# A change to a kernel

A Trainium2 kernel in Tile. Each change is traced through the code before it is run; then its result is given, and at the end why.

## The inputs

From the reference program:

~~~python
D_MODEL = 1024
BATCH = 1
SEQ = 2048
DEPTH = 1
DEC_BATCH = 1
DEC_SEQ = 64
PAST_LEN = 4096
CHUNK = 64
D_MIX = D_MODEL
D_DELTA = D_MIX // 2
D_POOL = D_MIX - D_DELTA
N_DHEADS = 4
HEAD_DIM = D_DELTA // N_DHEADS
D_QKV = 3 * D_DELTA
CONV_W = 4
POOL_WINDOWS = (2, 4, 8, 16)
N_POOL_GROUPS = len(POOL_WINDOWS)
POOL_GROUP = D_POOL // N_POOL_GROUPS
POOL_HIST = max(POOL_WINDOWS) - 1
D_IN = D_QKV + D_DELTA + 2 * N_DHEADS + D_POOL
D_FF = -(-8 * D_MODEL // (3 * 256)) * 256
EPS = 1e-6
kernel_name = "hybrid_gdn_pool_stream_step"
_drawn_inputs = setup_inputs
def setup_inputs(seed: int = 0) -> dict:
    key = jax.random.key(seed)
    ks = jax.random.split(key, 24)
    nrm = lambda k, shape, s: jax.random.normal(k, shape, jnp.float32) * s
    dt = jnp.exp(jax.random.uniform(ks[8], (DEPTH, N_DHEADS), jnp.float32, np.log(1e-3), np.log(0.1)))
    return {
        "x_prompt": nrm(ks[0], (BATCH, SEQ, D_MODEL), 1.0),
        "x_sample": nrm(ks[1], (DEC_BATCH, DEC_SEQ, D_MODEL), 1.0),
        "state_conv": nrm(ks[2], (DEPTH, DEC_BATCH, CONV_W - 1, D_QKV), 1.0),
        "state_delta": nrm(ks[3], (DEPTH, DEC_BATCH, N_DHEADS, HEAD_DIM, HEAD_DIM), 0.3),
        "state_pool": nrm(ks[4], (DEPTH, DEC_BATCH, POOL_HIST, D_POOL), 1.0),
        "norm1_w": 1.0 + nrm(ks[5], (DEPTH, D_MODEL), 0.05),
        "w_in": nrm(ks[6], (DEPTH, D_MODEL, D_IN), D_MODEL ** -0.5),
        "conv_w": nrm(ks[7], (DEPTH, CONV_W, D_QKV), CONV_W ** -0.5),
        "a_log": jnp.log(jax.random.uniform(ks[9], (DEPTH, N_DHEADS), jnp.float32, 1.0, 16.0)),
        "dt_bias": dt + jnp.log(-jnp.expm1(-dt)),
        "onorm_w": 1.0 + nrm(ks[10], (DEPTH, HEAD_DIM), 0.05),
        "pool_w": nrm(ks[11], (DEPTH, N_POOL_GROUPS, POOL_GROUP, POOL_GROUP), POOL_GROUP ** -0.5),
        "pool_scale": 1.0 + nrm(ks[12], (DEPTH, D_POOL), 0.1),
        "w_out": nrm(ks[13], (DEPTH, D_MIX, D_MODEL), D_MIX ** -0.5),
        "norm2_w": 1.0 + nrm(ks[14], (DEPTH, D_MODEL), 0.05),
        "w_gate": nrm(ks[15], (DEPTH, D_MODEL, D_FF), D_MODEL ** -0.5),
        "w_up": nrm(ks[16], (DEPTH, D_MODEL, D_FF), D_MODEL ** -0.5),
        "w_down": nrm(ks[17], (DEPTH, D_FF, D_MODEL), D_FF ** -0.5),
        "normf_w": 1.0 + nrm(ks[18], (D_MODEL,), 0.05),
    }
def setup_inputs(seed=0):
    import zlib
    import numpy as np
    out = dict(_drawn_inputs(seed))
    spreads = {}
    factors = {'onorm_w': 2.68}
    for name, (base, spread) in spreads.items():
        noise = np.random.default_rng([zlib.crc32(name.encode()), seed]).standard_normal(out[name].shape)
        drawn = base * np.exp(spread * noise) if base else spread * noise
        out[name] = __import__('jax').numpy.asarray(drawn.astype(out[name].dtype))
    for name, factor in factors.items():
        out[name] = (out[name] * factor).astype(out[name].dtype)
    return out
~~~

## The kernel

This version passes the check below. Parts that the changes do not touch are left out, as marked.

~~~python
import collections
import heapq
from contextlib import ExitStack
import concourse.bass as bass
import concourse.tile as tile
from concourse import mybir
from concourse._compat import with_exitstack
F16 = mybir.dt.float16
BF16 = mybir.dt.bfloat16
F32 = mybir.dt.float32
F32R = mybir.dt.float32r
AF = mybir.ActivationFunctionType
# ... lines 13 to 15 left out
P = 128
D = 1024
KT = D // P
SEQ = 2048
DEC = 64
NTOK = SEQ + DEC
C = 128
NF = 22
EPS = 1e-6
NH = 4
WIN = (2, 4, 8, 16)
HP = 15
PB = (512, 512, 512, 512)
NB = tuple(n + (DEC if j == 0 else 0) for j, n in enumerate(PB))
T0 = tuple(sum(NB[:j]) for j in range(len(NB)))
NBLK = len(PB)
MB = max(NB)
SO = PB[0] + 3
PSO = PB[0] + HP
# ... lines 35 to 38 left out
PX = PB[0] + 2 * HP + DEC
# ... lines 40 to 47 left out
class Machine:
# ... lines 49 to 51 left out
        self.nc, self.ops, self.seen, self.boost, self.n = nc, [], {}, 0, 0
# ... lines 53 to 56 left out
        self.wire = 0.0
# ... lines 58 to 61 left out
    def span(ap):
        size = mybir.dt.size(ap.dtype)
# ... lines 64 to 66 left out
        if ap.space == DRAM:
            W = t.shape[-1]
# ... lines 69 to 72 left out
        W = pat[0][0]
        row, lo = divmod(off, W)
# ... lines 75 to 81 left out
    def note(self, eng, name, args, kw):
# ... lines 83 to 87 left out
        first = "out" if "out" in kw else 0
# ... lines 89 to 110 left out
    def tile(self, name, tag, bufs, early, behind):
        self.tiles[name] = [tag, False, 0, 0.0, early]
        if behind:
            self.slots.setdefault(tag, [])
            self.later[tag] = bufs
        else:
            self.slots.setdefault(tag, [0.0] * bufs)
        self.queue.setdefault(tag, collections.deque()).append(name)
# ... lines 119 to 139 left out
        ps = any(x.space == PSUM for x in ins + [out])
# ... lines 141 to 248 left out
    def pick(self, ready, t):
        others = sorted(x for x in ready if x[2].kind != "r")
        if others:
            first = others[0]
            held = self.last == "r" and len(others) < len(ready) and t < min(x[2].ready + HOLD[x[0] >= 0] for x in others)
            if held:
                first = min(x for x in ready if x[2].kind == "r")
            ready.remove(first)
            heapq.heapify(ready)
            return first[2]
        return heapq.heappop(ready)[2]
    def run(self, op, t):
        op.start = t
        if op.eng == "tensor":
# ... lines 263 to 265 left out
            elif kind == "r":
                if op.ready <= free:
                    op.start = max(op.ready, free - (0.028 if self.last == "h" else 0.081))
                op.occ, op.lat = op.occ + 0.087, op.lat + 0.087
            elif self.last == "h":
                op.occ, op.lat = op.occ + 0.054, op.lat + 0.054
            else:
                op.occ, op.lat = op.occ + 0.02, op.lat + 0.02
            self.at, self.last = op.start, kind
# ... lines 275 to 281 stand in the diff
                other = "gpsimd" if op.eng == "vector" else "vector"
                more = min(max(self.busy[other] - t, 0.0), op.occ)
                op.occ, op.lat = op.occ + more, op.lat + more
                self.busy[op.eng] = t + op.occ
            self.free[op.eng] = t + op.occ
    def done(self, p, q):
        if p.eng == q.eng and p.eng != "sync":
            return p.start + (0.0 if p.eng == "tensor" else p.lat + self.OWN[p.eng] if id(p) in q.reads else p.occ)
# ... lines 290 to 292 left out
class Engine:
    def __init__(self, machine, eng):
        self.machine, self.eng = machine, eng
    def __getattr__(self, name):
        return lambda *args, **kw: self.machine.note(self.eng, name, args, kw)
class Pool:
    def __init__(self, machine, pool, early=False, behind=False):
        self.machine, self.pool, self.early, self.behind = machine, pool, early, behind
    def tile(self, shape, dtype, tag, name=None, bufs=1):
        t = self.pool.tile(shape, dtype, tag=tag, name=name, bufs=bufs)
        self.machine.tile(t.tensor.name, (id(self.pool), tag), bufs, self.early, self.behind)
        return t
@with_exitstack
def hybrid_kernel(ctx, tc, a, o):
    nc = machine = Machine(tc.nc)
    act = nc.scalar.activation
    tt = nc.vector.tensor_tensor
# ... lines 310 to 315 left out
    def mm(out, lhsT, rhs, start, stop, **kw):
        nc.tensor.matmul(out, lhsT, rhs, start=start, stop=stop, **kw)
        n = 1
        for d in out.shape[1:]:
            n *= d
        cost(n, rhs.dtype)
# ... lines 322 to 325 left out
        def __init__(self, gen, after=0.0, hot=False):
# ... lines 327 to 363 left out
    def pool(name, where=ctx, early=False, behind=False, **kw):
        return Pool(machine, where.enter_context(tc.tile_pool(name=name, bufs=1, **kw)), early, behind)
    cpool, wpool, opool = pool("cpool"), pool("wpool"), pool("opool")
# ... lines 367 to 371 left out
    cp1, gp = pool("cp1", p1, True), pool("gp", p1, True)
    x2d = dpool.tile([KT, P, NTOK], F32, tag="x2d", name="x2d")
    wpd = dpool.tile([KT, P, 512], F32, tag="wpd", name="wpd")
    od = dpool.tile([KT, P, PB[-2]], F32, tag="od", name="od")
    wsd = {"win": dpool.tile([21, 2, P, 1024], F32, tag="wnd", name="wnd"),
           "wout": dpool.tile([KT, 2, P, 1024], F32, tag="wod", name="wod")}
    gsd = {nm: dpool.tile([NF, P, 1024], F32, tag=f"g{nm}", name=f"g{nm}") for nm in KEEP}
    hpd = dpool.tile([NB2, 7, 4, P, N2], F32, tag="hpd", name="hpd")
    def psmm(name):
        if banks:
            banks.append(banks.pop(0))
        tag, n = banks[-1] if banks else ("mm", PSM)
        return psp.tile([P, 512], F32, tag=tag, name=name, bufs=n)
    psg = psmm
    def bank(i, name):
# ... lines 387 to 400 stand in the diff
    nc.vector.memset(onec, 1.0)
    qeps = cpool.tile([P, 1], F32, tag="qeps", name="qeps")
# ... lines 403 to 408 stand in the diff
        win = [("win", m) for m in range(21)]
        at = 5 + 4 * OUT_AFTER
        if j < NBLK - 1:
            plan += win[:at] + ([("wout", m) for m in range(KT)] if j else []) + win[at:]
        else:
            plan += win[:9] + win[17:] + win[9:17]
    plan += [("wout", m, i) for i in range(2) for m in range(KT)]
# ... lines 416 to 428 left out
    for op in order:
        if op[0] == "gu":
            plan.append(("gu", op[2]))
        else:
            plan += [("dn", m, *groups[op[2]]) for m in range(KT)] * len(halves(*op[1:])) if plain(*op[1:]) else [
                ("ds", m, *groups[op[2]]) for m in range(KT // 2)]
# ... lines 435 to 438 left out
    def wtiles(nm, second=False):
# ... lines 440 to 446 left out
    def prep():
        key = plan[state["at"]]
        state["at"] += 1
        if key in stored and key[0] != "gu":
            parts = []
            for i in range(2):
                t = wtiles(f"p{i}")[1]()
                nc.sync.dma_start(out=flat(t), in_=wsd[key[0]][key[1], i])
                parts.append(t)
        elif key[0] in ("win", "wout"):
            parts = []
            for i in range(2):
                raw, t = (f() for f in wtiles(f"p{i}"))
                src = a[key[0]][key[1]][:, 512 * i : 512 * i + 512]
                nc.sync.dma_start(out=raw, in_=wpd[key[1]] if key[0] == "wout" and i else src)
                if key == ("win", 0):
                    r3, h3, l3 = (x.rearrange("p (k c) -> p k c", c=P) for x in (raw, t[:, 0], t[:, 1]))
                    nc.gpsimd.memset(l3[:, :, 64:].bitcast(F32), 0.0)
                    nc.scalar.copy(l3[:, :, :64], r3[:, :, :64])
                    nc.scalar.copy(h3[:, :, :64], r3[:, :, :64])
                    tt(h3[:, :, 64:], r3[:, :, 64:], l3[:, :, :64].bitcast(F32), ALU.subtract)
                else:
                    wsplit(t, raw)
                parts.append(t)
            if len(key) == 2:
                due.append((key, [(wsd[key[0]][key[1], i], t) for i, t in enumerate(parts)]))
        elif key[0] == "dn":
            _, m, f0, G = key
            raw, parts = (f() for f in wtiles("d", m % 2 == 0))
            nc.sync.dma_start(out=raw[:, : G * P], in_=a["wd"][m][:, f0 * P : (f0 + G) * P])
            wsplit(parts, raw, G * P, nc.vector)
        elif key[0] == "ds":
            parts = prep_down(*key[1:])
        else:
            parts = prep_strassen(key)
        ready.append((key, parts))
        while due and due[0][0] != key:
            k, done = due.pop(0)
            for dst, t in done:
                nc.sync.dma_start(out=dst, in_=flat(t))
            stored.add(k)
# ... lines 488 to 503 left out
        for nm, src in (("11", "11"), ("S1", "21"), ("22", "22"), ("12", "12")):
            get(nm, src)
        for nm in ("S3", "S2", "S4"):
# ... lines 507 to 512 left out
        for i, nm in enumerate(FW):
# ... lines 514 to 517 left out
    def prep_down(m, f0, G):
# ... lines 519 to 530 left out
        for i, (nms, raw) in enumerate(((("11", "12"), top), (("S3", "S1"), s31), (("S2", "S4"), s24), (("22",), low[:, right]))):
            part = wtiles(f"d{nms[0]}", i % 2 == 1)[1]()
# ... lines 533 to 541 left out
    def weights(*key):
        weights_ahead()
        k, hl = ready.pop(0)
        assert k == key, (k, key)
        return hl
    def dense(ps, w, acts, lo, n, at=lambda k: (k // 4, k % 4), first=True, last=True):
# ... lines 548 to 555 left out
        ps = psg(nm)[:, :N2]
# ... lines 557 to 562 left out
    def split(dst, sl, src):
        nc.scalar.copy(dst[:, 0, sl], src)
        tt(dst[:, 1, sl], src, dst[:, 0, sl].bitcast(F32), ALU.subtract)
    class Block:
        def __init__(self, j):
# ... lines 568 to 570 left out
            self.kept = j == NBLK - 2
            self.nch = self.PB // C
            self.subs = S0 if self.dec else ((0, self.NB),)
            def segs(sample):
                if not self.dec:
                    return [(0, 0, self.PB, 0)]
                cut = S0[1][0]
                return [(0, 0, cut, 0), (1, 0, self.PB - cut, cut), (1, self.PB - cut, DEC, sample)]
            self.segs, self.psegs = segs(SO), segs(PSO)
            self.YW = SO + DEC if self.dec else self.PB
            self.PW = HP + (PSO + DEC if self.dec else self.PB)
    def stream_x(src, nm, t0, tag="xs"):
# ... lines 583 to 587 left out
    def rstd_pe(tag, r, src, subs, pool, ttag, tbufs):
        for lo, n in subs:
            rs = r[:, lo : lo + n]
            ps = psg(f"rp{tag}{lo}")
            for k in range(KT):
                sq = pool.tile([P, n], F32, tag=ttag, name=f"sq{k}{tag}{lo}", bufs=tbufs)
                act(sq[:, :n], src(k, lo, n), AF.Square)
                mm(ps[:, :n], ones, sq[:, :n], start=k == 0, stop=k == KT - 1)
# ... lines 596 to 601 stand in the diff
            for k in range(KT):
                x = src(k, lo, n)
                if k == 0:
                    act(rs, x, AF.Square)
                else:
                    sq = pool.tile([P, n], F32, tag=ttag, name=f"sq{k}{tag}{lo}", bufs=tbufs)
                    act(sq[:, :n], x, AF.Square)
                    eng.tensor_tensor(out=rs, in0=rs, in1=sq[:, :n], op=ALU.add)
# ... lines 610 to 616 stand in the diff
        nc.scalar.copy(four[:, :, 0, sl], src)
        tt(four[:, :, 1, sl], src, four[:, :, 0, sl].bitcast(F32), ALU.subtract)
    from_x0 = lambda k, lo, n: x0[k // 4][:, k % 4, lo : lo + n]
    def norm_stats(B):
        if B.j == 1:
            B.r = wpool.tile([P, 512], F32, tag="xc", name="rn1", bufs=XBUFS["xc"])
        else:
            B.r = cpool.tile([P, TB2], F32, tag="r", name=f"rn{B.j}")
        if B.j == 0:
            for _ in rstd_pe("n1_0", B.r, from_x0, S0, gp, "ext", 4):
                pass
        else:
            Chain(rstd(f"n1_{B.j}", B.r, stream_x(a["xT"], "xa", B.t0), [(0, B.NB)], gp, "ext", 4, nc.gpsimd))
    def norm_apply(B):
        hh = [bp.tile([P, 4, 2, MB], F32R, tag=f"h{i}", name=f"h{i}_{B.j}") for i in range(2)]
        B.h = [(k, hh[k // 4][:, k % 4]) for k in range(KT)]
        src = stream_x(a["xT"], "xb", B.t0)
        machine.boost = BOOST
        for lo, n in S0 if B.j == 0 else [(0, B.NB)]:
            sl = slice(lo, lo + n)
            for k in range(KT):
                w, h = n1w[:, k : k + 1], B.h[k][1]
                if B.j == 0:
                    t = from_x0(k, lo, n)
                    act(h[:, 0, sl], t, AF.Copy, scale=w)
                    stt(h[:, 1, sl], t, w, h[:, 0, sl].bitcast(F32), ALU.mult, ALU.subtract)
                else:
# ... lines 644 to 653 stand in the diff
            lo = B.subs[p][0] + b
            tt(dst, pp[p][:, b : b + n], B.r[:, lo : lo + n], ALU.mult)
        else:
            nc.scalar.copy(dst, pp[p][:, b : b + n])
    def project(B, *ms):
        ws = [weights("win", m) for m in ms]
        out = [[bank("ok"[i], f"pp{m}_{i}") if m == B.j == 0 else psmm(f"pp{B.j}_{m}_{lo}")
                for i, (lo, n) in enumerate(B.subs)] for m in ms]
        for ks in (range(4), range(4, KT)) if len(ms) > 1 else (range(KT),):
            for m, w, pss in zip(ms, ws, out):
# ... lines 664 to 667 left out
        return out if len(ms) > 1 else out[0]
    def one_k(B, m, w, ps, k, sl):
        t, c = B.h[k][1], slice(k % 4 * P, k % 4 * P + P)
        if m:
            for q, (wi, ai) in enumerate(((0, 0), (0, 1), (1, 0))):
                mm(ps, w[:, wi, c], t[:, ai, sl], start=k == 0 and q == 0, stop=k == KT - 1 and q == 2)
        else:
            cross = (ps, w[:, 1, c], t[:, 1, sl], False, False)
            both = (ps, w[:, 0, c], t[:, 0, sl], k == 0, k == KT - 1)
            for x in (both, cross) if k == 0 else (cross, both):
                mm(*x)
    B = Block(0)
# ... lines 680 to 685 left out
    for nm, w in CONSTS:
# ... lines 687 to 694 left out
    schist = names["sconv"].rearrange("p (m t) -> p m t", t=3)
    sphist = names["spool"].rearrange("p (m t) -> p m t", t=HP)
# ... lines 697 to 708 left out
    negm = cp1.tile([P, P], BF16, tag="negm", name="negm")
    nc.vector.tensor_copy(negm, lm_f[:, 7])
    negm2 = cp1.tile([P, P], BF16, tag="negm2", name="negm2")
    nc.vector.tensor_copy(negm2, lm_f[:, 7])
    nc.vector.memset(negm2[:DEC, DEC:], -1e30)
    id16 = cp1.tile([P, P], F16, tag="id16", name="id16")
    nc.vector.tensor_copy(id16, ident)
    idbf = cp1.tile([P, P], BF16, tag="idbf", name="idbf")
    nc.vector.tensor_copy(idbf, ident)
    chist = cp1.tile([P, 12, 3], F32, tag="chist", name="chist")
    nc.vector.memset(chist, 0.0)
    phist = cp1.tile([P, 4, HP], F32, tag="phist", name="phist")
    nc.vector.memset(phist, 0.0)
    Sp = cp1.tile([P, NH, P], F32, tag="Sp", name="Sp")
    nc.vector.memset(Sp, 0.0)
    def bc(t, nch, n):
        return t.unsqueeze(1).to_broadcast([t.shape[0], nch, n])
    fronts = []
    seqs = []
    class Front:
        def __init__(self, tag, B, h, Yqk, Yvz, c0):
            self.tag, self.B, self.h, self.Yqk, self.Yvz, self.c0 = tag, B, h, Yqk, Yvz, c0
            self.off = c0 * C
# ... lines 732 to 734 left out
        def ps(self, name):
            return bank(self.i % NLEV, name)
        def before(self, n, what):
            return lambda: self.i < n or getattr(fronts[self.i - n], what)
        def chunk(self, i, c):
            Y, r = (self.Yqk, i) if i < 2 else (self.Yvz, 0)
            return Y[:, r, self.off + c * C : self.off + (c + 1) * C]
        def e(self, t):
            if self.h is None:
                return self.B.ECs[:, t]
            return self.B.EC[:, self.c0 : self.c0 + 2, 4 * t + self.h]
        def rowmm(self, ps, start):
            G = self.B.Ghl
            if self.h is None:
                for h in range(NH):
                    mm(ps[:, h * DEC : (h + 1) * DEC], selp[:, h, :].to_broadcast([P, P]), G[:, SO : SO + DEC],
                       start=start, stop=start or h == NH - 1)
            else:
                mm(ps[:, : 2 * C], selp[:, self.h, :].to_broadcast([P, P]), G[:, self.off : self.off + 2 * C],
                   start=start, stop=True)
        def negmm(self, ps):
            G = self.B.Ghl
            if self.h is None:
                for h in range(NH):
                    mm(ps[:, h * DEC : (h + 1) * DEC], G[:, SO : SO + P], seln[:, h, :].to_broadcast([P, DEC]),
                       start=False, stop=False)
            else:
# ... lines 762 to 768 stand in the diff
            gt = lambda shape, dt, t, bufs, n="": gp.tile(shape, dt, tag=t, name=f"{t.split('_')[0]}{n}_{tag}", bufs=bufs)
            slot = self.i % NLEV
            lev = lambda dt, t, n="", shape=[P, 2, C], bufs=1: gt(shape, dt, f"{t}_{slot}", bufs, n)
            yield self.before(NOUT, "used")
            kn = self.kn = gt([P, 3, 2], F32, "kn", NOUT + 1)
            ktl = self.ktl = gt([P, 2, P], F32, "ktl", NOUT)
# ... lines 775 to 781 left out
            act(kn[:, 2], kn[:, 2], AF.Ln, bias=epsc)
            act(kn[:, 0], kn[:, 2], AF.Exp, scale=0.5)
            act(kn[:, 1], kn[:, 2], AF.Exp, scale=-1.0)
            tt(kn[:, 1], kn[:, 1], self.e(1), ALU.mult)
            ts(kn[:, 2], kn[:, 1], -1.0, None, ALU.mult)
            yield self.before(NLEV, "levels")
            TV32 = lev(F32, "TV32", "", [P, 2, 2, C])
            gb = self.ps(f"gb_{tag}")
            self.rowmm(gb, True)
            EG = TV32[:, 0]
            act(EG, two(gb), AF.Exp)
            EL = self.EL = gt([P, NH if self.h is None else 2, 1], F32, "EL", NOUT)
            n = DEC if self.h is None else C
# ... lines 795 to 804 stand in the diff
            nc.gpsimd.tensor_tensor(out=U, in0=Gam, in1=bc(ident, 2, C), op=ALU.subtract)
            yield LAT_G
            ps = self.ps(f"gr_{tag}")
            for c in range(2):
                ck = slice(self.off + c * C, self.off + (c + 1) * C)
                mm(ps[:, c * 2 * C : (c + 1) * 2 * C], chunk(1, c), self.Yqk[:, :, ck], start=True, stop=True)
            v = ps.rearrange("p (c t n) -> p c t n", t=2, n=C)
            for c in range(2):
                stt(U[:, c], v[:, c, 1, :], kn[:, 1, c : c + 1], U[:, c], ALU.mult, ALU.mult)
            tt(Gam, v[:, :, 0, :], Gam, ALU.mult)
# ... lines 815 to 817 left out
            for l in range(nlev):
                Um = lev(F16, "Um", l, bufs=2)
                nc.gpsimd.tensor_tensor(out=Um, in0=U, in1=bc(lmask[:, l], 2, C), op=ALU.mult)
                new = TV32 if l == nlev - 1 else lev(F16, f"TV{l % 2}", l, [P, 2, 2, C])
                py = self.ps(f"py{l}_{tag}")
                for c in range(2):
                    mm(py[:, c * C : (c + 1) * C], Um[:, c], id16 if l == 0 else TV[:, 0, c], start=True, stop=True)
                if l == 0:
                    idb = bc(id16, 2, C)
                    tt(new[:, 0], idb, two(py), ALU.subtract)
                    nc.gpsimd.tensor_tensor(out=new[:, 1], in0=idb, in1=Um, op=ALU.subtract)
                else:
                    Yt = lev(F16, "Yt", l)
                    nc.scalar.copy(Yt, two(py))
                    yield LAT_A
                    pt = self.ps(f"pt{l}_{tag}")
                    for c in range(2):
                        mm(pt[:, c * C : (c + 1) * C], TV[:, 1, c], Yt[:, c], start=True, stop=True)
                    for c in range(2):
                        mm(pt[:, (c + 2) * C : (c + 3) * C], Yt[:, c], TV[:, 1, c], start=True, stop=True)
                    tt(new, TV, pt.rearrange("p (t c n) -> p t c n", t=2, n=C), ALU.subtract)
# ... lines 839 to 844 left out
            for c in range(2):
                mm(pf[:, c * C : (c + 1) * C], U[:, c], T[:, c], start=True, stop=True)
            tt(F, F, two(pf), ALU.subtract)
            yield LAT_F
            px = self.ps(f"px0_{tag}")
            for c in range(2):
                mm(px[:, c * C : (c + 1) * C], F[:, c], V[:, c], start=True, stop=True)
            tt(T, V, two(px), ALU.add)
            yield LAT_D
            yield self.before(NX, "used")
            X = self.X = gt([P, 2, C], F32, "X", NX)
            px = self.ps(f"px1_{tag}")
            for c in range(2):
                mm(px[:, c * C : (c + 1) * C], F[:, c], T[:, c], start=True, stop=True)
            tt(X, V, two(px), ALU.add)
            self.levels = True
            ptr2 = self.ps(f"ptv_{tag}")
            vtk = self.vtk = gt([P, 2, P], F32, "vtk", NX)
# ... lines 863 to 868 left out
    class Head:
        def __init__(self, tag, B, h, Yqk, Yvz):
            self.tag, self.B, self.h, self.Yqk, self.Yvz = tag, B, h, Yqk, Yvz
            self.prior, self.done = seqs[-1] if seqs else None, False
            seqs.append(self)
            self.f = [Front(f"{tag}{i}", B, h, Yqk, Yvz, 2 * i) for i in range(1 if h is None else 2)]
            for i, f in enumerate(self.f):
                Chain(f.all(), LAT_SILU + 0.5 * i, True)
            Chain(self.all(), LAT_SILU, True)
        def norm(self, W, po, qsq):
            osq = gp.tile([P, 512], F32, tag="osq", name=f"osq_{self.tag}", bufs=2)
            act(osq[:, :W], po[:, :W], AF.Square)
# ... lines 881 to 887 stand in the diff
            nc.gpsimd.tensor_tensor(out=osq[:, :W], in0=osq[:, :W], in1=self.Yvz[:, 1, :W], op=ALU.mult)
            return osq
        def squares(self, W):
            qsq = gp.tile([P, 512], F32, tag="osq", name=f"qsq_{self.tag}", bufs=2)
            act(qsq[:, :W], self.Yqk[:, 0, :W], AF.Square, scale=P * EPS**0.5)
            return qsq
        def all(self):
            yield lambda: (self.prior is None or self.prior.done) and self.f[0].done
            yield from self.sample() if self.h is None else self.prompt()
            self.done = True
        def prompt(self):
# ... lines 899 to 902 left out
            for f in self.f:
                yield lambda: f.done
                for c in range(2):
                    pk = bank("k", f"pk{c}_{f.tag}")
                    mm(pk[:, :P], f.chunk(1, c), S, start=True, stop=True)
                    rhs = gp.tile([P, P], F32, tag="rhs", name=f"rhs{c}_{f.tag}", bufs=2)
                    stt(rhs, pk[:, :P], f.e(0)[:, c : c + 1], f.vtk[:, c, :], ALU.mult, ALU.subtract)
                    yield LAT_D
                    mm(pk[:, P : 2 * P], f.X[:, c], rhs, start=True, stop=True)
                    vn = gp.tile([P, P], F32, tag="vn", name=f"vn{c}_{f.tag}", bufs=2)
                    act(vn, pk[:, P : 2 * P], AF.Copy, scale=f.kn[:, 2, c : c + 1])
                    yield LAT_D
                    osl = slice((f.c0 + c) * C, (f.c0 + c + 1) * C)
                    mm(pk[:, 2 * P : 3 * P], f.ktl[:, c, :], vn, start=True, stop=True)
                    mm(po[:, osl], S, f.Qd[:, c, :], start=True, stop=False)
                    mm(po[:, osl], vn, f.QKG[:, c], start=False, stop=True)
# ... lines 919 to 921 left out
            osq = yield from self.norm(512, po, qsq)
# ... lines 923 to 927 left out
        def sample(self):
# ... lines 929 to 932 left out
            vnm = gp.tile([P, PX], F32, tag="ext", name=f"vnm_{tag}", bufs=4)[:, :512].rearrange(
                "p (c i n) -> p c i n", i=2, n=P)
# ... lines 935 to 958 left out
            osq = yield from self.norm(2 * C, po, qsq)
            split4(self.B.o4, slice(PB[0], MB), osq[:, : 2 * C].rearrange("p (h n) -> p h n", n=DEC))
    def rows(B, pab):
# ... lines 962 to 984 left out
        for lo, n in chunks:
            nc.vector.tensor_tensor_scan(Rt[0:4, lo : lo + n], ones[0:4, :n], Rt[0:4, lo : lo + n], 0.0,
                                         ALU.mult, ALU.add)
        for c, (lo, n) in enumerate(chunks):
# ... lines 989 to 994 left out
        for c, (lo, n) in enumerate(chunks):
            mm(pc[:n, c * 12 : c * 12 + 12], Rt[:, lo : lo + n], sel12, start=True, stop=True)
        act(EC[:, :nch, :], pc[:, : 12 * nch].rearrange("p (c t) -> p c t", t=12), AF.Exp)
        if B.dec:
            ECs = B.ECs = cp1.tile([P, 3, 2], F32, tag="ECs", name="ECs")
            for i in range(2):
                t = slice(i * DEC, (i + 1) * DEC)
                act(ECs[t], pc[t, 12 * nch : 12 * nch + 12].rearrange("p (t c i) -> p t c i", t=3, i=2)[:, :, :, i], AF.Exp)
            YW += DEC
        nc.vector.tensor_copy(Ghl[0:32, :YW], Rt[0:32, :YW])
        tt(Ghl[32:64, :YW], Rt[0:32, :YW], Ghl[0:32, :YW].bitcast(F32), ALU.subtract)
    stash = [wpool.tile([P, 512], F32, tag="xc", name=f"st{i}", bufs=XBUFS["xc"]).rearrange("p (i n) -> p i n", i=2) for i in range(2)]
    def silu(Yt, nm):
        E = gp.tile([P, SO + P], F32, tag="w2", name=f"E{nm}", bufs=2)[:, : Yt.shape[1]]
        act(E, Yt, AF.Exp, scale=-1.0)
        act(E, E, AF.Ln, bias=onec)
        act(E, E, AF.Exp, scale=-1.0)
        tt(Yt, Yt, E, ALU.mult)
    def head_project(B, h, first=None):
        j = B.j
        if len(heads) >= NY:
            drain(lambda: heads[-NY].done)
        Yqk = gp.tile([P, 2, 512], F32, tag="Yqk", name=f"Yqk{j}_{h}", bufs=NY)
        Yvz = gp.tile([P, 2, 512], F32, tag="Yvz", name=f"Yvz{j}_{h}", bufs=NY)
        Yi = [Yqk[:, 0], Yqk[:, 1], Yvz[:, 0], Yvz[:, 1]]
        hs = slice(h * DEC, (h + 1) * DEC)
        Si = [stash[i // 2][:, i % 2, hs] for i in range(4)]
        for i in range(3):
            m = 4 * i + h
            ext = gp.tile([P, PX], F32, tag="ext", name=f"ext{j}_{m}", bufs=4)
            nc.gpsimd.tensor_copy(ext[:, 0:3], chist[:, m, :])
            if B.dec:
                nc.gpsimd.tensor_copy(ext[:, SO : SO + 3], schist[:, m, :])
            pp = first if first and i == 0 else project(B, 1 + 4 * h + i)
            for p, b, n, dst in B.segs:
# ... lines 1030 to 1036 stand in the diff
                    stt(y, ext[:, lo + t : lo + t + n], convw[:, m, t : t + 1], y, ALU.mult, ALU.add)
        pp = project(B, 4 + 4 * h)
        for p, b, n, dst in B.segs:
            evict(B, Yi[3][:, dst : dst + n] if dst < B.PB else Si[3], pp, p, b, n)
        for i, Yt in enumerate(Yi):
            silu(Yt, f"{i}_{j}_{h}")
        out = [Head(f"p{j}_{h}_", B, h, Yqk, Yvz)]
        if B.dec and h == NH - 1:
# ... lines 1045 to 1048 left out
    def pool_group(B, g, pp):
        j, PW, win = B.j, B.PW, WIN[g]
        pe = gp.tile([P, PX], F32, tag="ext", name=f"pe{j}_{g}", bufs=4)
        nc.gpsimd.tensor_copy(pe[:, 0:HP], phist[:, g, :])
        if B.dec:
            nc.gpsimd.tensor_copy(pe[:, PSO : PSO + HP], sphist[:, g, :])
        for p, b, n, dst in B.psegs:
# ... lines 1056 to 1062 stand in the diff
            lo = 2 * step - 1
            nc.gpsimd.tensor_tensor(out=nx[:, lo:PW], in0=cur[:, lo:PW], in1=cur[:, lo - step : PW - step],
                                    op=ALU.add)
            cur, step = nx, 2 * step
        dd = gp.tile([P, PX], F32, tag="pw", name=f"pd{j}_{g}", bufs=2)
        stt(dd[:, HP:PW], cur[:, HP:PW], 1.0 / win, pe[:, HP:PW], ALU.mult, ALU.subtract)
        if j == 0:
            tt(dd[:, HP : HP + 16], cur[:, HP : HP + 16], pcnt[:, g, :], ALU.mult)
            tt(dd[:, HP : HP + 16], dd[:, HP : HP + 16], pe[:, HP : HP + 16], ALU.subtract)
        yield 8.0
        if B.kept:
            nc.sync.dma_start(out=od[4 + g], in_=dd[:, HP:PW])
            return
        yield lambda: B.o is not None
        for s0, sn, dst in [(0, B.PB, 0)] + ([(B.PB, DEC, PSO)] if B.dec else []):
            split(B.o[4 + g], slice(s0, s0 + sn), dd[:, HP + dst : HP + dst + sn])
    def fold_pool():
        for g in range(4):
            ts(poolw[:, g, :], poolw[:, g, :], psc[:, g : g + 1], None, ALU.mult)
            for i in range(2):
# ... lines 1083 to 1088 left out
                mm(ps, poolw[:, g, :], t, start=True, stop=True)
                nc.scalar.copy(t, ps)
                nc.sync.dma_start(out=wpd[sl, :, g * P : (g + 1) * P].rearrange("m p c -> p m c"), in_=t3)
                yield LAT_APPLY
    def new_o(B, pool=None, tag="op", bufs=2):
        four = [(pool or opool).tile([P, 4, 2, MB], F32R, tag=tag or f"h{k}", name=f"op{k}_{B.j}", bufs=bufs) for k in range(2)]
        B.o, B.o4 = [four[k // 4][:, k % 4] for k in range(KT)], four[0]
    def pools(B):
        for gs in ((0,), (1,), (2,), (3,)) if B.dec else ((0,), (1,), (2, 3)):
            pps = project(B, *(17 + g for g in gs))
            for g, pp in zip(gs, pps if len(gs) > 1 else (pps,)):
# ... lines 1100 to 1113 stand in the diff
                    tt(x, ps[:, :n], x, ALU.add)
                    nc.sync.dma_start(out=x2d[m, :, B.t0 + lo : B.t0 + lo + n], in_=x)
    def stats2(b, pool, tag, tbufs):
        r = cpool.tile([P, TB2], F32, tag="r", name=f"r{b}")
        src = stream_x(x2d, f"xd{b}_", TB2 * b)
        yield from rstd(f"n2_{b}", r, src, SUBS2, pool, tag, tbufs, nc.gpsimd)
# ... lines 1120 to 1129 left out
        for k in range(4):
# ... lines 1131 to 1133 left out
            gt(out=t3, in0=b22, in1=b12, op=ALU.subtract)
# ... lines 1135 to 1138 left out
            gt(out=b12, in0=b12, in1=b11, op=ALU.subtract)
# ... lines 1140 to 1143 left out
            gt(out=t2, in0=b22, in1=b12, op=ALU.subtract)
# ... lines 1145 to 1155 left out
    for j in range(NBLK):
        first = None
        if j:
            pab, first = project(B, 0, 1)
        else:
            pab = project(B, 0)
        machine.boost = HOT_ROWS
        rows(B, pab)
        machine.boost = 0
        blocks.append(B)
        nxt = Block(j + 1) if j + 1 < NBLK else None
        B.heads, B.pools = [], []
# ... lines 1168 to 1187 left out
        if nxt is not None:
            pools(B)
            norm_apply(nxt)
        prev, B = B, (nxt if nxt is not None else B)
    hq = {}
    def load_h(b, names):
        for nm in names:
            for k in range(4):
# ... lines 1196 to 1201 left out
                nc.scalar.copy(t[:, 0], raw)
                (nc.gpsimd if b and k in HPOOL else nc.vector).tensor_tensor(
                    out=t[:, 1], in0=raw, in1=t[:, 0].bitcast(F32), op=ALU.subtract)
# ... lines 1205 to 1208 left out
    machine.boost = BOOST
# ... lines 1210 to 1213 left out
    machine.boost = 0
    out_proj(last_prev)
    stats0.wait()
    hA = [bp.tile([P, 6, 2, N2], F32R, tag=f"h{i}", name=f"hA{i}") for i in range(2)]
    for i in range(12):
        hq.setdefault(FH[i // 4], []).append(hA[i // 6][:, i % 6])
    Chain(load_h(0, FH[:3]))
# ... lines 1221 to 1227 stand in the diff
    p1.close()
    f2 = pool("f2", behind=True)
    wq["pool"] = f2
    banks += [("mm", PSM), ("bk", 1), ("mm", PSM), ("bo", 1), ("mm", PSM)] + [(f"b{i}", 1) for i in range(NLEV)]
    for nm in FH[3:]:
# ... lines 1233 to 1236 left out
    def new_y(b):
        ys = [f2.tile([P, 2, N2], F32, tag=f"y{m}", name=f"y{m}_{b}") for m in range(KT)]
# ... lines 1239 to 1241 left out
    def final_norm(b, ys):
        for i in range(2):
            rf = cpool.tile([P, TB2], F32, tag="r", name=f"rf{b}_{i}")
            src = lambda k, *_: ys[k][:, i]
            yield from rstd(f"nf{b}_{i}_", rf, src, [(0, N2)], f2, "t", TB, nc.gpsimd)
            for k in range(KT):
# ... lines 1248 to 1251 left out
        lo = b * TB2 + i * N2
        stt(y, y, nfw[:, k : k + 1], rf[:, :N2], ALU.mult, ALU.mult)
        nc.sync.dma_start(out=o["yT"][k, :, lo : lo + N2], in_=y)
    def last_norm(b, ys, i, done):
        rf = tmp(f"rf{b}_{i}")
        for k in range(KT):
# ... lines 1258 to 1265 left out
        ps = psg(f"rpnf{b}_{i}")[:, :N2]
        mm(ps, ones, rf, start=True, stop=False)
        mm(ps, ones, sq, start=False, stop=True)
        act(rf, ps, AF.Ln, bias=epsc, scale=1.0 / D)
        act(rf, rf, AF.Exp, scale=-0.5)
# ... lines 1271 to 1277 left out
        machine.boost = HURRY
        what(*args)
        machine.boost = 0
    def by_half(n):
        return [(k, wi, 0) for k in range(n) for wi in (0, 1)] + [(k, 0, 1) for k in range(n)]
    def gate_up(b, f):
# ... lines 1284 to 1286 left out
        def add(ps, nw, nh, first=False):
            for n, (i, wi, ai) in enumerate(by_half(4)):
                mm(ps, w[nw][:, wi, i * P : (i + 1) * P], hq[nh][i][:, ai, :], start=first and n == 0, stop=n == 11,
                   skip_group_check=not first)
# ... lines 1291 to 1337 left out
    def factors(b, f, u, v):
# ... lines 1339 to 1341 left out
        def split(nm, x):
            hi, lo = t[nm]
# ... lines 1344 to 1347 left out
        for nm, x in (("11", u[:, 0]), ("21", v[:, 0]), ("22", v[:, 1])):
# ... lines 1349 to 1353 left out
        for nm, x in (("T1", u[:, 1]), ("T2", t2), ("T3", t3), ("T4", t4)):
            split(nm, x)
        return t
    def down_strassen(b, gi, hs, ys):
        f0, G = groups[gi]
        for m in range(KT // 2):
            w = weights("ds", m, f0, G)
            x, y, z = (psmm(f"d{i}{b}_{gi}_{m}")[:, :N2] for i in "xyz")
            for ps, nw, nh, j, i in ((x, "11", "11", 0, 0), (y, "S1", "T1", 1, 1), (z, "12", "21", 0, 0), (x, "S2", "T2", 0, 1),
                                     (y, "S4", "22", 0, 1), (x, "S3", "T3", 1, 1), (x, "22", "T4", 1, 0)):
                first = nw in ("11", "S1", "12")
# ... lines 1365 to 1381 left out
    for op in order:
        b = op[1]
        if op[0] == "gu":
# ... lines 1385 to 1390 left out
            if b in SDOWN:
                gi = max(g for g, (f0, G) in enumerate(groups) if f0 <= f)
                if plain(b, gi):
                    if f == groups[gi][0] or f == groups[gi][0] + 2:
                        two = opool.tile([P, 2, 2, TB2], F32R, tag="op", name=f"h3l{f}", bufs=2)
                    for i in range(2):
                        split(two[:, f % 2], slice(i * N2, (i + 1) * N2), h3[f][:, i])
                    h3[f] = two[:, f % 2]
# ... lines 1399 to 1413 left out
                    Chain(last_norm(b, ys[b], *which, done))
                down(b, op[2], hs, ys[b], which, done)
            if op[2] == len(groups) - 1 and b + 1 < NB2:
                nxt = Chain(between(b))
# ... lines 1418 to 1429 stand in the diff
LAT_F = 1.2
LAT_TV = 2.0
LAT_G = 4.53
LAT_SILU = 7.08
LAT_STAT = 1.63
LAT_APPLY = 1.69
# ... lines 1436 to 1442 stand in the diff
WAIT_STAT = 8.46
CONSTS = (("ident", 128), ("convw", 48), ("onw", 1), ("psc", 4), ("pcnt", 64), ("poolw", 512), ("sgn", 1),
          ("dtb", 1), ("alog", 1), ("sel12", 12), ("sel", 4), ("sconv", 36), ("spool", 60), ("sdelta", 512))
def _layout(inp):
# ... lines 1447 to 1452 left out
    r["xT"] = xa.T.reshape(KT, P, NTOK)
# ... lines 1454 to 1464 left out
    for h in range(NH):
# ... lines 1466 to 1541 left out
~~~

## The check

Each version is built for the chip and then run in the instruction-level simulator with its race detector on. The run must end, and the outputs must be finite and agree with the reference within bounds. A version can fail by a data race, a semaphore race, a deadlock, NaN or inf, wrong values, a read of memory that it has not written, or a refusal by the build. The simulator fills memory that was never written with NaN and refuses most reads of bytes that still belong to an earlier tile. Tile gives a tile its slot at its first write; tiles of one tag take their slots in the order in which the code first writes them, while other ready work may be reordered; a deadlock over slots is found when the kernel is built. The race detector takes semaphore waits and drains, with what follows from them, as order. Queue order serves between TensorE's matmuls and transposes, except in the row-tile case below; on another engine it does not order a compute instruction's write after an earlier compute instruction's read, whatever the distance. It also counts as data races, when nothing orders them, two engines on one PSUM bank and 32-partition quadrant, reads included; two matmuls from different row tiles of one tiling mode into one bank and quadrant; and two Pool instructions in which different Q7 cores both read or both write the same 16 partitions, the cores being counted from each operand's start partition. A wait on an engine's compute instruction covers its earlier compute instructions. Most reads of SBUF or PSUM bytes last written under another tensor's name are refused, padding included.

## Change 1, to the kernel above

~~~diff
--- before.py
+++ after.py
@@ -275,7 +275,7 @@
             self.free["tensor"] = op.start + op.occ
         elif op.eng == "sync":
             self.free["sync"] = t + op.occ
-            self.wire = max(self.wire, t + op.occ) + op.size / (400e3 if op.size > 300000 else 320e3)
+            self.wire = max(self.wire, t + op.occ) + op.size / (320e3 if op.size < 300000 else 300e3 if op.store else 400e3)
             op.lat = self.wire + 1.35 - t
         else:
             if op.port:
@@ -387,14 +387,15 @@
         return psp.tile([P, 512], F32, tag=f"b{i}", name=name, bufs=1)
     x0 = [opool.tile([P, 4, NB[0]], F32, tag="op", name=f"x0_{i}", bufs=2) for i in range(2)]
     S0 = (0, NB[0] // 2), (NB[0] // 2, NB[0] // 2)
-    for lo, n in S0:
-        for i in range(2):
-            nc.sync.dma_start(out=x0[i][:, :, lo : lo + n],
-                              in_=a["xT"][4 * i : 4 * i + 4, :, lo : lo + n].rearrange("k p t -> p k t"))
     CW = a["consts"].shape[1]
     consts = cp1.tile([P, CW], F32, tag="consts", name="consts")
     ones = cpool.tile([P, P], F32, tag="ones", name="ones")
     nc.vector.memset(ones, 1.0)
+    idle = psmm("idle")
+    for i in range(WARM):
+        mm(idle[:, :P], ones, ones, start=True, stop=True)
+    onesr = cpool.tile([P, P], F32R, tag="onesr", name="onesr")
+    nc.vector.tensor_copy(onesr, ones)
     epsc = cpool.tile([P, 1], F32, tag="epsc", name="epsc")
     nc.vector.memset(epsc, EPS)
     onec = cpool.tile([P, 1], F32, tag="onec", name="onec")
@@ -403,6 +404,10 @@
     nc.vector.memset(qeps, P * EPS * EPS)
     nw = cpool.tile([P, 3 * KT], F32, tag="nw", name="nw")
     nc.sync.dma_start(out=nw, in_=a["nw"])
+    for lo, n in S0:
+        for i in range(0, KT, 2):
+            nc.sync.dma_start(out=x0[i // 4][:, i % 4 : i % 4 + 2, lo : lo + n],
+                              in_=a["xT"][i : i + 2, :, lo : lo + n].rearrange("k p t -> p k t"))
     n1w, n2w, nfw = (nw[:, i * KT : (i + 1) * KT] for i in range(3))
     plan = []
     for j in range(NBLK):
@@ -596,6 +601,11 @@
             act(rs, ps[:, :n], AF.Ln, bias=epsc, scale=1.0 / D)
             act(rs, rs, AF.Exp, scale=-0.5)
             yield (lo, n)
+    def colsum(ps, x, hi, lo):
+        nc.scalar.copy(hi, x)
+        tt(lo, x, hi.bitcast(F32), ALU.subtract)
+        mm(ps, onesr, hi, start=True, stop=False)
+        mm(ps, onesr, lo, start=False, stop=True)
     def rstd(tag, r, src, subs, pool, ttag, tbufs, eng):
         for lo, n in subs:
             rs = r[:, lo : lo + n]
@@ -610,7 +620,7 @@
                 yield LAT_STAT
             yield WAIT_STAT
             ps = psg(f"rp{tag}{lo}")
-            mm(ps[:, :n], ones, rs, start=True, stop=True)
+            colsum(ps[:, :n], rs, *(pool.tile([P, n], F32R, tag=ttag, name=f"{i}{tag}{lo}", bufs=tbufs) for i in ("hi", "lo")))
             act(rs, ps[:, :n], AF.Ln, bias=epsc, scale=1.0 / D)
             act(rs, rs, AF.Exp, scale=-0.5)
     def split4(four, sl, src):
@@ -644,10 +654,10 @@
                     t = src(k, lo, n)
                     stt(t, t, w, B.r[:, sl], ALU.mult, ALU.mult)
                     split(h, sl, t)
-            if B.j == lo == 0:
-                machine.boost = 2 * BOOST
-                prep()
-                machine.boost = BOOST
+                if B.j == lo == 0 and k == 1:
+                    machine.boost = 2 * BOOST
+                    prep()
+                    machine.boost = BOOST
         machine.boost = 0
     def evict(B, dst, pp, p, b, n):
         if B.j == 0:
@@ -762,7 +772,7 @@
                 for c in range(2):
                     at = self.off + c * C
                     mm(ps[:, c * C : (c + 1) * C], G[:, at : at + C], seln[:, self.h, :].to_broadcast([P, C]),
-                       start=False, stop=False)
+                       start=False, stop=c == 1, skip_group_check=True)
         def all(self):
             tag, chunk = self.tag, self.chunk
             two = lambda ps: ps[:, : 2 * C].rearrange("p (c n) -> p c n", n=C)
@@ -795,10 +805,12 @@
             nc.gpsimd.tensor_copy(EL, EG.rearrange("p c n -> p (c n)").rearrange("p (e n) -> p e n", n=n)[:, :, n - 1 : n])
             Qd = self.Qd = gt([P, 2, C], F32, "Qd", NOUT)
             tt(Qd, self.Yqk[:, 0, self.off : self.off + 2 * C].rearrange("p (c n) -> p c n", n=C), EG, ALU.mult)
-            dd = self.ps(f"dd_{tag}")
-            mm(dd[:, : 2 * C], idbf, bc(negm2 if self.h is None else negm, 2, C), start=True, stop=False)
+            dd = gb if self.h is not None else self.ps(f"dd_{tag}")
+            mm(dd[:, : 2 * C], idbf, bc(negm2 if self.h is None else negm, 2, C), start=dd is not gb, stop=False,
+               skip_group_check=dd is gb)
             self.negmm(dd)
-            self.rowmm(dd, False)
+            if dd is not gb:
+                self.rowmm(dd, False)
             Gam = self.QKG = gt([P, 2, C], F32, "Gam", NOUT)
             act(Gam, two(dd), AF.Exp)
             U = lev(F32, "Gst")
@@ -881,7 +893,10 @@
             tt(osq[:, :W], osq[:, :W], qsq[:, :W], ALU.add)
             yield LAT_A
             ps = bank("k", f"os_{self.tag}")
-            mm(ps[:, :W], ones, osq[:, :W], start=True, stop=True)
+            if seqs[-1] is self and self.B.j == NBLK - 1:
+                mm(ps[:, :W], ones, osq[:, :W], start=True, stop=True)
+            else:
+                colsum(ps[:, :W], osq[:, :W], *(gp.tile([P, 512], F32R, tag="osh", name=f"os{i}_{self.tag}", bufs=2)[:, :W] for i in "hl"))
             act(osq[:, :W], ps[:, :W], AF.Ln, bias=qeps, scale=1.0 / P)
             act(osq[:, :W], osq[:, :W], AF.Exp, scale=-0.5)
             stt(osq[:, :W], po[:, :W], onw, osq[:, :W], ALU.mult, ALU.mult)
@@ -1030,7 +1045,7 @@
                 evict(B, ext[:, 3 + dst : 3 + dst + n], pp, p, b, n)
             nc.gpsimd.tensor_copy(chist[:, m, :], ext[:, B.PB : B.PB + 3])
             if B.dec:
-                nc.sync.dma_start(out=o["csamp"][m], in_=ext[:, SO + DEC : SO + DEC + 3])
+                nc.gpsimd.tensor_copy(schist[:, m, :], ext[:, SO + DEC : SO + DEC + 3])
             for y, lo, n in [(Yi[i], 0, B.PB)] + ([(Si[i], SO, DEC)] if B.dec else []):
                 act(y, ext[:, lo : lo + n], AF.Copy, scale=convw[:, m, 0:1])
                 for t in range(1, 4):
@@ -1056,7 +1071,7 @@
             evict(B, pe[:, HP + dst : HP + dst + n], pp, p, b, n)
         nc.gpsimd.tensor_copy(phist[:, g, :], pe[:, B.PB : B.PB + HP])
         if B.dec:
-            nc.sync.dma_start(out=o["psamp"][g], in_=pe[:, PSO + DEC : PSO + DEC + HP])
+            nc.gpsimd.tensor_copy(sphist[:, g, :], pe[:, PSO + DEC : PSO + DEC + HP])
         cur, step = pe, 1
         while step < win:
             nx = gp.tile([P, PX], F32, tag="pw", name=f"pw{j}_{g}_{step}", bufs=2)
@@ -1100,14 +1115,15 @@
                 B.pools.append(Chain(pool_group(B, g, pp)))
     def out_proj(B):
         acts = [(k, B.o[k]) for k in (4, 5, 6, 7, 0, 1, 2, 3)]
+        first = 4 if B.kept else KT - 1
         late = [B.j - NBLK + 2] if B.j >= NBLK - 2 else []
         src = stream_x(a["xT"], "xc", B.t0, "xc")
-        for ms in ((0, 1), *((m,) for m in range(2, KT))) if B.kept else ((m,) for m in range(KT)):
+        for ms in ((0, 1), *((m,) for m in range(2, KT))) if B.kept or B.j == NBLK - 1 else ((m,) for m in range(KT)):
             ws = [weights("wout", m, *late) for m in ms]
             for lo, n in B.subs:
                 xs = [src(m, lo, n) for m in ms]
                 pss = [psmm(f"pz{B.j}_{m}_{lo}") for m in ms]
-                for part in (acts[:4], acts[4:]) if len(ms) > 1 else (acts,):
+                for part in (acts[:first], acts[first:]) if len(ms) > 1 else (acts,):
                     for w, ps in zip(ws, pss):
                         dense(ps, w, part, lo, n, first=part[0] is acts[0], last=part[-1] is acts[-1])
                 for m, x, ps in zip(ms, xs, pss):
@@ -1221,7 +1237,7 @@
     drain(lambda: all(g.done for g in B.heads) and all(c.done for c in B.pools))
     out_proj(B)
     drain()
-    for nm, t in (("cprompt", chist), ("pprompt", phist)):
+    for nm, t in (("cprompt", chist), ("pprompt", phist), ("csamp", schist), ("psamp", sphist)):
         nc.sync.dma_start(out=o[nm].rearrange("m p t -> p m t"), in_=t)
     for nm, t in (("dprompt", Sp), ("dsamp", Ss)):
         nc.sync.dma_start(out=o[nm].rearrange("h k v -> k h v"), in_=t)
@@ -1418,12 +1434,13 @@
     drain()
     machine.issue()
 AHEAD = 3
+WARM = 12
 PSM = 3
 BOOST = 100000
 HOLD = 0.4, 3.0
 BACKLOG, IDLE, AHEAD_OPS = 4.0, 0.0, 400
 MARGIN = {"tensor": 0.25, "vector": 0.1, "scalar": 0.1, "gpsimd": 0.1, "sync": 2.0}
-NY, NLEV, NOUT, NX = 3, 3, 5, 3
+NY, NLEV, NOUT, NX = 3, 3, 3, 2
 XBUFS = {"xs": 4, "xc": 3}
 LAT_A = 1.5
 LAT_D = 1.5
@@ -1436,7 +1453,7 @@
 TB = 7
 LATER = 1
 HURRY = 400
-KEEP = ("S1", "S2", "S3", "S4")
+KEEP = ("11", "S1", "S2", "12", "S3", "S4", "22")
 HOT_ROWS = BOOST
 HPOOL = (0, 1, 2, 3)
 LAT_LOAD = 0.6
~~~

### Trace

1. Hunks in order.
- a. `self.wire`: cost model; new name `op.store`.
- b. `x0` loads move below the `nw` load, in pairs of k; new PSUM tile `idle` (tag `mm`) with `WARM` = 12 matmuls; new F32R tile `onesr`.
- c. New `colsum`: hi/lo split, two matmuls; used in `rstd` with tag `ttag` (`ext` at bufs 4, `t` at bufs 7).
- d. `prep()` moves inside the k loop at k == 1.
- e. `negmm`: `stop=c == 1`, `skip_group_check`; `dd` becomes `gb` for prompt fronts.
- f. `Head.norm` calls `colsum` with new tag `osh`, bufs 2.
- g. `csamp`/`psamp` go through `schist`/`sphist` in `consts`, stored at the end.
- h. `out_proj`: split point `first`, pair (0, 1) for the last block too.
- i. `NOUT` 5→3, `NX` 3→2, `KEEP` 4→7 names.

2. Hunk a. Does `op.store` exist? The op record is built in `note` and lines 119 to 248, left out. The expression reads it only for DMAs of 300000 bytes or more. An `x0` load is 128×2×288×4 = 294912 bytes, below that; a `stored` weight load of 1024 fp32 per partition is 524288 bytes and reaches it. The printed lines neither define nor exclude it.

3. Hunk b, loads. i = 0, 2, 4, 6 writes `x0[0][:, 0:2]`, `x0[0][:, 2:4]`, `x0[1][:, 0:2]`, `x0[1][:, 2:4]`, for lo = 0 and 288 with n = 288. All 8 k × 576 columns are written. `x0[0]` is still first written before `x0[1]`, matching tag order.

4. Hunk b, `idle`. Twelve matmuls, each `start=True, stop=True`, into `idle[:, :128]` after the `ones` memset. Same engine, full array, so queue order serves. Nothing reads `idle`; its slot frees after trip 11 and the next `mm` tiles rotate over `PSM` = 3. `onesr` is written by VectorE from `ones`, as an F32R output, before any `colsum`.

5. Hunk c. `hi` is written by ScalarE, `lo` by `tt` from `x` and `hi.bitcast(F32)`, all SBUF on partitions 0 to 127. Both matmul operands are F32R, n = 512 for block statistics, one bank. Are two slots free? `hi` and `lo` are created together after the last `sq` was added into `rs`; their readers are the two matmuls in the same call, with no yield between. At tag `ext` with four slots, other holders are `ext` tiles of `head_project` (held across `project`), `pe` (held across `yield 8.0`, but its last read `stt(dd…)` precedes it) and `vnm` (one tile). Two slots remain reachable. `hi` is written before `lo`, in creation order. For `stats2` the `tbufs` value is in left-out lines; bufs 1 there would deadlock, and the call is not printed.

6. Hunk d. The indentation places the `if` inside `for k`, after the if/else; it fires once, at j = 0, lo = 0, k = 1. `plan` order is unchanged. Only priorities shift.

7. Hunk e, group by hand for a prompt front. `rowmm(gb, True)` writes columns 0:256 with start and stop, setting the written-bits there. `act(EG, two(gb), AF.Exp)` reads it. Then `idbf @ negm` with `start=False` adds on columns 0:256; `negmm` c = 0 adds on 0:128, c = 1 on 128:256 with stop. Are the bits still set? The Trainium skill, PSUM page, states that `last_mm` leaves them set until the next `first_mm` matmul covering that bank and quadrants, and that a synchronised read mid-group is allowed. Between `gb` and `dd` the printed lines hold no yield and no other `self.ps`, and bank `b{slot}` belongs to this tile until release. The sum is row + mask − column, the same three terms as before in another order; −1e30 still swamps the rest and `Exp` gives 0. The ScalarE read against the later PE write is a write-after-read on one tile, which Tile orders with a wait. Both accumulating matmuls carry `skip_group_check`.

8. Hunk e, sample front. `h is None`: `dd` is a fresh tile, `start=True`, four `negmm` with no stop, then `rowmm(dd, False)` stopping at h = 3. That path is unchanged.

9. Hunk f. `osh` has two slots, `h` then `l`, both consumed inside the call; heads run in sequence through `prior.done`. W = 512 or 256, sliced `[:, :W]`, so only written columns are read. The bank `k` group is start then stop. Space in `gp`: `osh` adds 2×2048 = 4096 bytes; `ktl`, `Qd`, `Gam` at 1024 bytes each lose two slots, 6144 bytes; `X`, `vtk` lose one, 2048 bytes. Net −4096 and a little more. `onesr` adds 512 bytes in `cpool`, which stays through phase 2; that total cannot be formed.

10. Hunk g. Is the history overwritten before it is read? For m = 4i + h, `ext[:, SO:SO+3]` takes `schist[:, m]` first; the new Pool copy overwrites it later, from columns 579:582, inside `PX` = 606 and written by the evict at 518:582. `B.dec` holds for block 0 only, so each m is read once. Likewise `sphist[:, g]`: read into 527:542, overwritten from 591:606, written by the evict at 542:606. The Pool operands of these copies start at partition 0, so between them each core keeps its 16 partitions; the write-after-read is on tile `consts`, tracked by Tile. The final DMAs stand before `p1.close()`, while `cp1` is live, with views [P, 12, 3] and [P, 4, 15] matching `chist` and `phist`.

11. Hunk h. Last block, ms = (0, 1): parts are `acts[:7]` and `acts[7:]`; first flag on k = 4, last on k = 3. Two `mm` banks of three, two `xc` tiles of three, two weight sets: the kept block already holds the same amounts. `weights` pops m = 0 then 1, as `plan` lists `("wout", m, 1)`. For single ms `first` is unused.

12. Hunk i, ring depth. Front i waits `before(3, "used")`, then `before(2, "used")` before `X`. Order in block 0: fronts 0 to 7 for four heads, front 8 the sample. Head h consumes fronts 2h, 2h+1 in order, after its prior. Front 0, 1: no wait. Front 2's `X` needs front 0 used, which needs only front 0 done. Front 8 needs front 6 used, by head 3, which precedes the sample head. Front 9 needs 7. Every wait points at an earlier front, so no cycle forms, provided `used` is set per front (lines 919 to 921, left out); set per head, front 2h+1 needs 2h−1 of the prior head, which also closes. `before(NLEV, "levels")`: front 2 holds bank b2 while waiting for front 0's use, which takes banks `k` and `o` only.

13. `KEEP` with seven names sizes `gsd` in DRAM; its readers lie in `prep_strassen`, left out, and its stores are issued in `prep` from `due`.

14. Weighing. No printed line leads to a fault. The riskiest new access is the accumulation onto `gb` after its group was stopped and read; `self.rowmm(gb, True)` sets the bits over all 256 columns and no start intervenes. Open points are `op.store`, `tbufs` for `stats2`, the `KEEP` path and phase 2 space, all at least partly in unprinted lines. The forecast is a pass.

Verdict before the run: it passes the check (chance of passing: 76 in 100).

### Result

The version passed the check.

## Why change 1 passed

A near version produced NaN or inf:

~~~text
NonfiniteError: the PE array's copy of I-7581's weights has 5 nonfinite elements, 0.030517578125%
~~~

From that version to this one (the hunks that bear on the fault; 2 others are left out):

~~~diff
--- before.py
+++ after.py
@@ -754,13 +754,13 @@
                 return self.B.ECs[:, t]
             return self.B.EC[:, self.c0 : self.c0 + 2, 4 * t + self.h]
-        def rowmm(self, ps):
+        def rowmm(self, ps, start):
             G = self.B.Ghl
             if self.h is None:
                 for h in range(NH):
                     mm(ps[:, h * DEC : (h + 1) * DEC], selp[:, h, :].to_broadcast([P, P]), G[:, SO : SO + DEC],
-                       start=True, stop=True)
+                       start=start, stop=start or h == NH - 1)
             else:
                 mm(ps[:, : 2 * C], selp[:, self.h, :].to_broadcast([P, P]), G[:, self.off : self.off + 2 * C],
-                   start=True, stop=True)
+                   start=start, stop=True)
         def negmm(self, ps):
             G = self.B.Ghl
@@ -768,5 +768,5 @@
                 for h in range(NH):
                     mm(ps[:, h * DEC : (h + 1) * DEC], G[:, SO : SO + P], seln[:, h, :].to_broadcast([P, DEC]),
-                       start=False, stop=h == NH - 1, skip_group_check=True)
+                       start=False, stop=False)
             else:
                 for c in range(2):
@@ -798,5 +798,5 @@
             TV32 = lev(F32, "TV32", "", [P, 2, 2, C])
             gb = self.ps(f"gb_{tag}")
-            self.rowmm(gb)
+            self.rowmm(gb, True)
             EG = TV32[:, 0]
             act(EG, two(gb), AF.Exp)
@@ -806,9 +806,12 @@
             Qd = self.Qd = gt([P, 2, C], F32, "Qd", NOUT)
             tt(Qd, self.Yqk[:, 0, self.off : self.off + 2 * C].rearrange("p (c n) -> p c n", n=C), EG, ALU.mult)
-            mm(gb[:, : 2 * C], idbf, bc(negm2 if self.h is None else negm, 2, C), start=False, stop=False,
-               skip_group_check=True)
-            self.negmm(gb)
+            dd = gb if self.h is not None else self.ps(f"dd_{tag}")
+            mm(dd[:, : 2 * C], idbf, bc(negm2 if self.h is None else negm, 2, C), start=dd is not gb, stop=False,
+               skip_group_check=dd is gb)
+            self.negmm(dd)
+            if dd is not gb:
+                self.rowmm(dd, False)
             Gam = self.QKG = gt([P, 2, C], F32, "Gam", NOUT)
-            act(Gam, two(gb), AF.Exp)
+            act(Gam, two(dd), AF.Exp)
             U = lev(F32, "Gst")
             nc.gpsimd.tensor_tensor(out=U, in0=Gam, in1=bc(ident, 2, C), op=ALU.subtract)
~~~

The riskiest edit is accumulating onto `gb` after its group stopped. The Trainium skill's PSUM page gives the deciding rule: a `first_mm` matmul clears the written-bits of the whole bank on its quadrants. A later matmul without it adds where a bit is set and overwrites where it is clear.

For a prompt front, `rowmm` is one `start=True` matmul over columns 0:256, so the mask and `negmm` add correctly.

For the sample front, `rowmm` issues four `start=True` matmuls of 64 columns each, and only 192:256 keeps its bits. The passing version has these four too, but there `gb` is only read by `Exp`. The line `dd = gb if self.h is not None else self.ps(f"dd_{tag}")` gives the sample a fresh tile, opened by the mask matmul with start over 0:256; `self.rowmm(dd, False)` then adds the row term.

The near version ran the mask matmul on `gb` with `start=False` for every front. On the sample it overwrote columns 0:192, so three heads lost the row term and `Gam` took `Exp` of an unbalanced sum. The message counts 5 of 16384 elements, a 128×128 weight operand. It does not name I-7581's tile; the F16 `Um`, built from `Gam` through `U`, is likely. A chip run: not run.

The trace in hindsight. Steps 7 and 8 decided it: one start over 256 columns for prompt fronts, a fresh `dd` for the sample. Step 8 never said why the sample cannot share `gb`.

Step 5, "its last read `stt(dd…)`", is false for j == 0: the last read of `pe` is the following `tt` on `pe[:, HP : HP + 16]`, still before the yield. The same step's "their readers are the two matmuls" omits the `tt` in `colsum`, which also reads `hi`. Step 6, "Only priorities shift", is too narrow: `prep()` is also recorded earlier, between k = 1 and k = 2. Step 14, "sets the bits over all 256 columns", holds for prompt fronts only; the sample keeps 64.

Steps 2, 5, 12 and 13 rested on left-out lines; step 7 guessed the value in `negm`, step 10 that `schist` lies in `consts`. The pass settles `op.store`, `tbufs`, `KEEP` and space, for the build and simulator.

To carry over. When a change drops a fresh PSUM tile and accumulates with `start=False` onto an earlier result, count the `start=True` matmuls that wrote that bank on every code path. On the quadrants that the last one writes, only the columns written by it or by a later matmul still add, provided that no 1- or 2-byte transpose into that bank and quadrants has followed; the rest are overwritten.
